# A change to a kernel

A Trainium2 kernel in raw Bass. Each change is traced through the code before it is run; then its result is given, and at the end why.

## The inputs

From the reference program:

~~~python
D_MODEL = 1024
BATCH = 1
SEQ = 1024
DEPTH = 2
NORM_EPS = 1e-6
D_FF = 4 * D_MODEL
QBLK = 128
NEG_INF = -1e30
FORCE_SCORE = 1e4
NUM_BUCKETS = 32
MAX_DISTANCE = 1024
LRU_WIDTH = D_MODEL // 2
LRU_BLOCKS = 8
LRU_BLOCK_DIM = LRU_WIDTH // LRU_BLOCKS
CONV_WIDTH = 4
LRU_C = 8.0
MLA_HEADS = 8
MLA_NOPE = 64
MLA_ROPE = 32
MLA_QK = MLA_NOPE + MLA_ROPE
MLA_V = 64
MLA_Q_RANK = 384
MLA_KV_RANK = 256
ROPE_THETA = 10000.0
HY_SPLITS = (LRU_WIDTH, LRU_WIDTH, MLA_Q_RANK, MLA_KV_RANK, MLA_ROPE)
HY_IN = sum(HY_SPLITS)
HY_OUT = LRU_WIDTH + MLA_HEADS * MLA_V
NSA_HEADS = 16
NSA_GROUPS = 2
NSA_HPG = NSA_HEADS // NSA_GROUPS
NSA_DK = 64
NSA_DV = 64
NSA_KV = NSA_GROUPS * NSA_DK
CMP_BLOCK = 32
CMP_STRIDE = 16
CMP_HIDDEN = 256
SLC_BLOCK = 64
SLC_TOPN = 8
WINDOW = 512
NSA_SPLITS = (NSA_HEADS * NSA_DK,) + (NSA_KV,) * 6 + (3 * NSA_HEADS,)
NSA_IN = sum(NSA_SPLITS)
NSA_OUT = NSA_HEADS * NSA_DV
N_EVEN = (DEPTH + 1) // 2
N_ODD = DEPTH // 2
~~~

The reference program's inputs, by name, type and shape:

~~~text
x: float32 [1, 1024, 1024]
rel_bias: float32 [32, 16]
norm_mix: float32 [2, 1024]
norm_mlp: float32 [2, 1024]
mlp_w1: float32 [2, 1024, 4096]
mlp_w2: float32 [2, 4096, 1024]
hy_w_in: float32 [1, 1024, 1696]
lru_conv_w: float32 [1, 4, 512]
lru_conv_b: float32 [1, 512]
lru_wa: float32 [1, 8, 64, 64]
lru_ba: float32 [1, 8, 64]
lru_wx: float32 [1, 8, 64, 64]
lru_bx: float32 [1, 8, 64]
lru_lambda: float32 [1, 512]
mla_q_norm: float32 [1, 384]
mla_kv_norm: float32 [1, 256]
mla_w_uq: float32 [1, 384, 768]
mla_w_ukv: float32 [1, 256, 1024]
mla_qn_q: float32 [1, 96]
mla_qn_k: float32 [1, 96]
hy_w_out: float32 [1, 1024, 1024]
nsa_w_in: float32 [1, 1024, 1840]
nsa_cmp_pos_k: float32 [1, 32, 64]
nsa_cmp_w1_k: float32 [1, 2048, 256]
nsa_cmp_w2_k: float32 [1, 256, 64]
nsa_cmp_pos_v: float32 [1, 32, 64]
nsa_cmp_w1_v: float32 [1, 2048, 256]
nsa_cmp_w2_v: float32 [1, 256, 64]
nsa_q_norm: float32 [1, 64]
nsa_k_norm: float32 [1, 3, 64]
nsa_w_out: float32 [1, 1024, 1024]
~~~

## The kernel

This version passes the check below. Parts that the changes do not touch are left out, as marked.

~~~python
from contextlib import ExitStack
import concourse.bass as bass
from concourse import mybir
F32 = mybir.dt.float32
F32R = mybir.dt.float32r
ALU = mybir.AluOpType
ACT = mybir.ActivationFunctionType
AX = mybir.AxisListType.X
P = 128
S = 1024
D = 1024
NT = S // P
# ... lines 13 to 50 left out
N_UP = 14
N_DOWN = 14
N_W = N_UP + N_DOWN
SUB_ORDER = (11, 12, 0, 1, 2, 3, 4, 5, 6, 7, 8, 9, 10, 13)
B11, B12, B21, B22 = range(4)
# ... lines 56 to 64 left out
def build_program(nc, xT, pieces, cst, sel, prm, gatew, relx, onehot, w1c, w2c, blkind, out):
    ctx = ExitStack()
    with ctx:
# ... lines 68 to 73 left out
        def at(name, word, shape, dt=F32):
            return nc.alloc_sbuf_tensor_at(name, shape, dt, offset=base + 4 * word)
# ... lines 76 to 128 left out
        RING = [A0 + 8192 + 1024 * i for i in range(4)] + [G0 + 1024 * i for i in range(3)]
        RH = [at("RH%d" % i, o, [P, HALF], F32R) for i, o in enumerate(RING)]
        RL = [at("RL%d" % i, o + HALF, [P, HALF], F32R) for i, o in enumerate(RING)]
# ... lines 132 to 224 left out
        hid_d = dram("hid_d", [N_UP, P, 7, HALF])
# ... lines 226 to 263 left out
            def __init__(self, sem, base):
                self.sem, self.base = sem, base
            def at(self, n):
                return self.sem, self.base + n
        s_raw = Again(l_cv, 12)
        s_shi = Again(l_conv, 4)
        s_slo = Again(l_gate, 8)
        u_add = Again(l_sig, 8)
        u_hi = Again(l_tanh, 4)
        u_lod = Again(l_exp, 4)
        u_lop = Again(l_ix, 4)
        f_up = Again(l_aa, 4)
        f_copy = Again(l_t2, 4)
        f_hid = Again(l_mult, 4)
        f_relu = Again(l_b, 8)
        sq21 = Again(l_scan, 4)
        f_dn = Again(l_done, 4)
        f_ev = Again(m_g, 5)
        f_res = Again(m_hi, 5)
        q_hi = Again(m_lo, 5)
        q_lo = Again(m_rs, 1)
        s_spill = Again(x_in[1], 16)
        f_back = Again(x_in[2], 16)
        p_out = Again(x_in[3], 16)
        p_in = Again(x_in[4], 16)
        u_in = [Again(oh_in, 32), Again(gw_in, 16)]
        f_out = [Again(cst_in, 16), Again(ones_ok, 1)]
        q_in = [Again(b_ready, 7), Again(b_evac, 7)]
        out_done = sem("out_done")
        w_in, t4_in, ki_in = sem("cmp_w_in"), sem("cmp_T4_in"), sem("block_rows_in")
        c_tp, c_mm, c_gelu, c_out, c_sm, c_sd, c_gate = (
            sem("cmp_" + x) for x in "TP mm gelu out small sd gate".split())
        gd_in = sem("gains_in")
        k_sc, k_tr, k_hi, k_lo, k_cp, k_zero = (sem("nsa_k_" + x) for x in "scaled tr hi lo copied zero".split())
        q_zero = sem("q_rows_zero")
        cb_in = sem("cb_in")
        t_st, t_tr, t_hi, t_lo = (sem("q_" + x) for x in "staged T hi lo".split())
        t_sv = [sem("q_saved0"), sem("q_saved1")]
        e_qk, e_add, e_max, e_sub, e_exp, e_norm, e_acc, e_gated, e_tp, e_tpev, e_pv, e_o = (
            sem("c_" + x) for x in "qk add max sub exp norm acc gated tp tpev pv o".split())
        i_tp, i_tpev, i_mm, i_dve, i_mtr, i_mtrev, i_sv = (
            sem("imp_" + x) for x in "tp tpev mm dve mtr mtrev saved".split())
        a_in = [sem("head_q_in0"), sem("head_q_in1")]
        r_in = [sem("head_bias_in0"), sem("head_bias_in1")]
        x_qk, x_max, x_exp, x_ri, x_nm, x_t, x_cpa, x_cpv, x_pv, x_ev = (
            sem("attn_" + x) for x in "qk max exp rinv gated T copy_act copy_dve pv out".split())
        block = ctx.enter_context(nc.Block())
        MLP_UNITS = 2
        T0, T1 = slice(0, HALF), slice(HALF, S)
        U_SIDE = (((U_hi[:, 0:4, T0]), (U_lo[:, 0:4, T0])), (SH[0], SL[0]), (SH[1], SL[1]),
                  (U_hi[:, 4:8, T0], U_lo[:, 4:8, T0]), (SH[2], SL[2]), (U_hi[:, 0:4, T1], U_lo[:, 0:4, T1]),
                  (U_hi[:, 4:8, T1], U_lo[:, 4:8, T1]))
        def sub_tile(b, i):
            if b == 2:
                c, t = ((0, T1), (1, T1), (2, T1), (3, T1), (6, T0), (7, T0), (4, T1))[i]
                return U_hi[:, c, t], U_lo[:, c, t]
            if i in (0, 1, 6):
                c = (2 * i if i < 2 else 4) + b
                return U_hi[:, c, T0], U_lo[:, c, T0]
            k, c = (i - 2) // 2, (i - 2) % 2 * 2 + b
            return SH[k][:, c, :], SL[k][:, c, :]
        def sub_raw(q, i):
            if q < 2:
                return HO[1 - q][:, i, :]
            if q % 2 == 0:
                return RHA[:, i, :] if i < 4 else RHB[:, i - 4, :]
            if i == 0:
                return RHC[:]
            return (U_rawh, U_raw)[(i - 1) // 3][:, 5 + (i - 1) % 3, T1]
        def sub_no(L, q, i):
            return 98 * L + (2 * i + q + 1 if q < 2 else 7 * q + i + 1)
        def sub_free(L, q, i):
            if q < 2:
                return f_up.at(7 * (14 * L + 13) + (1, 1, 2, 2, 3, 3, 4)[i])
            if q == 2:
                return f_up.at(7 * (14 * L + 14))
            return f_dn.at(14 * (14 * L + 2 * ((q - 3) // 2) + 1) + 2 * i + 2)
        def ring_free(L, n, i):
            if n == 0:
                return p_out.at(128 * L + 64 * (i // 4 + 1))
# ... lines 344 to 352 stand in the diff
            if n < N_UP:
                return RAW8[n % 2][:, q // 2 * 4:q // 2 * 4 + 4, q % 2 * P:(q % 2 + 1) * P]
            return RAW[n % 2][:, q, :].rearrange("p (k c) -> p k c", k=2)
        def ring(t, n):
            return t[:].rearrange("p (k c) -> p k c", k=4 if n < N_UP else 2)
        def units_in(L, n):
            return 16 * (14 * L + n // 2 + 1) + 16 * sum(m >= N_UP and m % 2 == n % 2 for m in range(n + 1)) + 16 * 7 * L
        def dram_piece(p):
            return p if p < P_IN1 else p - 4 + MLP_PIECES
        U_BANKS = ((4, 5, 6), (0, 1, 2))
        PROD_BANK = (0, 2, 0, 1, 0, 2, 0)
        D_BANKS = ((2, 3), (0, 1))
        def down_bank(d, i):
            return (D_BANKS[d % 2], (4, 5), (6, 7))[PROD_BANK[i]]
        EV = ((1, 2), (3, 4), (5, 6), (7, 7), (8, 9), (10, 10), (11, 11))
        def index(k, half):
            return 2 * k - 1 + half
        def out_bank(n):
            return n % 8 if n % 8 < 4 else 4 + n % 2
        def bank_user(n):
            return max(m for m in range(-1, n) if m < 0 or out_bank(m) == out_bank(n))
        Z1_BANKS = (0, 1, 2, 4, 5, 6, 7)
        def word(i):
            return i % 4
        def alone(eng):
            eng.sem_inc(waited, 1)
        cos = cs[:, C_ROPE:C_ROPE + 128].rearrange("p (t d) -> p t d", t=NT)
        sin = cs[:, C_ROPE + 128:C_ROPE + 256].rearrange("p (t d) -> p t d", t=NT)
        M_ORDER = (7, 6, 5, 4, 3, 2, 1, 0)
        M_STEP = MH // 2 * NT
        M_ALL = 2 * M_STEP
        M_PREP = ((4, 5), (6,), (7, 0), (1,), (2,), (3,), (), ())
        M_FIRST = (4, 5, 6, 7, 0, 1, 2, 3)
        K_ORDER = (2, 3, 4, 5, 0, 1, 6, 7)
        M_EDGE = [[f(k for k in range(NT) if M_ORDER[k] // 4 == b) for f in (min, max)] for b in range(2)]
        def m_unit(U):
            return U // (2 * NT) * 2 + U % 2, M_ORDER[U // 2 % NT]
        def m_halves(U):
            n = m_unit(U)[1] + 1
            return [(j, 4 * j, min(n, 4 * j + 4)) for j in range(1 + (n > 4))]
        def m_prep_of(s):
            return [(s // NT + 1, j) for j in M_PREP[s % NT] if s // NT + 1 < MH // 2]
        M_SEQ = [("head", 0, j) for j in M_FIRST]
        for s_ in range(M_STEP):
            M_SEQ += [("prob", 2 * s_, j) for j, _, _ in m_halves(2 * s_)]
            M_SEQ += [("head", *x) for x in m_prep_of(s_)]
            M_SEQ += [("prob", 2 * s_ + 1, j) for j, _, _ in m_halves(2 * s_ + 1)]
        M_NO = {x: n for n, x in enumerate(M_SEQ)}
        M_BY = [x[1] % 2 if x[0] == "prob" else x[2] % 2 if x[1] or x[2] < 4 else 0 for x in M_SEQ]
        def m_copied(n):
            return (a_cpa, a_cpv)[M_BY[n]], sum(b == M_BY[n] for b in M_BY[:n + 1])
        def m_last(U):
            return M_NO["prob", U, m_halves(U)[-1][0]]
        SEL, WIN = 0, 1
        STEPS = [x for k in range(NT) for x in ((SEL, NT - 1 - k), (WIN, NT - 1 - k))]
        N_S = len(STEPS)
        N_U = 2 * N_S
        N_STEP = NH // 2 * N_S
        N_ALL = 2 * N_STEP
        def unit(U):
            br, i = STEPS[U // 2 % N_S]
            k0 = 0 if br == SEL else max(i - WB, 0)
            return U // N_U * 2 + U % 2, br, i, k0, i + 1 - k0
        def first_col(nb):
            return P if nb == 5 else 0
        def cmax(hd):
            return sums[:, 8 * (hd % 2):8 * (hd % 2) + 8]
        def high(hd):
            return (QHH2, QHH)[hd // 2 % 2][:, hd % 2]
        def low_mask(hd):
            return (QLM2, QLM)[hd // 2 % 2][:, hd % 2]
        def out_T(b):
            t = ps[:, b, P - 1:P]
            return bass.AP(t.tensor, t.offset, [list(t.ap[0]), [P, 4], [-1, P]])
        def turned_q(rows):
            t = ps[0:rows, 0, P - 1:P]
            return bass.AP(t.tensor, t.offset, [list(t.ap[0]), [P, NT], [-1, P]])
        def mixed(c):
            return ZQ[:, :, c * P:(c + 1) * P]
        def max_on_pool(hd):
            return hd % 2 == 1
        def chunks(U, par=None):
            return sum(1 + (unit(V)[4] > 4) for V in range(U) if par is None or V % 2 == par)
# ... lines 436 to 445 left out
        def mlp_pe(pe, first_units, mm3, piece_read, pieces_read_now, sum_squares, spread, p0, layer):
# ... lines 447 to 481 left out
            def fast_up(u):
                gu = N_UP * layer + u
                for i in range(7):
# ... lines 485 to 502 left out
                    for k in range(4):
                        w = slice(k * P, (k + 1) * P)
                        last = mm3(ps[:, b, :], RH[i][:, w], RL[i][:, w], U_SIDE[i][0][:, k, :], U_SIDE[i][1][:, k, :],
                                   k == 0 and i in (0, 1, 3), k == 3, i not in (0, 1, 3))
                    last.then_inc(f_up.sem, 1)
            def fast_down(d):
                gd, n = N_DOWN * layer + d, N_UP + d
                for i in range(7):
# ... lines 511 to 523 left out
                    for m in range(2):
                        if i in (2, 4, 5, 6):
                            pe.wait_ge(*f_ev.at(11 * gd + EV[(0, 2, 1, 4)[(2, 4, 5, 6).index(i)]][m]))
                        for k in range(2):
                            w = slice(k * 256 + m * P, k * 256 + (m + 1) * P)
                            a_hi, a_lo = sub_tile((d // 2 * 2 + k) % 3, i)
                            last = mm3(ps[:, down_bank(d, i)[m], :], RH[i][:, w], RL[i][:, w], a_hi, a_lo,
# ... lines 531 to 542 left out
            for u in range(N_UP):
                fast_up(u)
            for d in range(N_DOWN):
                fast_down(d)
            pe.wait_ge(*f_ev.at(11 * N_DOWN * (layer + 1)))
            down(0, 0)
            down(1, 1)
        def mlp_act(act, layer):
# ... lines 551 to 566 left out
            def unit_high(n, i):
                w = N_W * L + n
# ... lines 569 to 573 left out
                src = ring(RT[i], n) if i in (1, 2) else quarter(n, (B11, None, None, B21, B12, B22, B11)[i])
                A(ring(RH[i], n), src, ACT.Copy).then_inc(u_hi.sem, 1)
            def put_aside(u, j):
                gu = N_UP * L + u
# ... lines 578 to 581 left out
            def hidden_last(u):
                gu = N_UP * L + u
# ... lines 584 to 612 left out
            for u in range(N_UP):
                for i in range(7):
# ... lines 615 to 619 left out
                    if u == N_UP - 1:
# ... lines 621 to 623 left out
            for d in range(N_DOWN - 1):
                for i in range(7):
                    unit_high(N_UP + d + 1, i)
                    if d + 2 < N_DOWN:
# ... lines 628 to 635 left out
        def mlp_dve(dve, sum_first, norm_steps, layer):
# ... lines 637 to 639 left out
            def comb_sum(j):
                A11, A12, A21, A22 = H[:, 0:4, T0], H[:, 4:8, T0], H[:, 0:4, T1], H[:, 4:8, T1]
                o, x, y, op = ((A22, A21, A22, ALU.add), (A21, A11, A21, ALU.subtract), (A11, A22, A11, ALU.subtract),
                               (A12, A12, A11, ALU.subtract))[j]
# ... lines 644 to 647 left out
            def comb_low(j):
# ... lines 649 to 651 left out
                V_.tensor_tensor(lo, src, hi.bitcast(F32), ALU.subtract).then_inc(s_slo.sem, 1)
            def unit_low(n, i):
                w = N_W * L + n
                dve.wait_ge(*u_hi.at(7 * w + i + 1))
                if i == 2:
                    dve.wait_ge(*u_add.at(4 * w + 4))
                src = ring(RT[i], n) if i in (1, 2) else quarter(n, (B11, None, None, B21, B12)[i])
                V_.tensor_tensor(ring(RL[i], n), src, ring(RH[i], n).bitcast(F32),
                                 ALU.subtract).then_inc(u_lod.sem, 1)
            def hidden_out(u, j):
                gu = N_UP * L + u
# ... lines 663 to 670 left out
                dve.wait_ge(*f_hid.at(10 * gu + 2 * j + 1))
                V_.scalar_tensor_tensor(o, o, 0.0, o, ALU.max, ALU.mult).then_inc(f_hid.sem, 1)
            def hidden_sums(u):
                gu = N_UP * L + u
                t = [HO[u % 2][:, i, :] for i in range(7)]
                dve.wait_ge(*sq21.at(gu + 1))
                dve.wait_ge(*f_hid.at(10 * gu + 6))
                V_.tensor_tensor(t[1], H21[:], t[6], ALU.add).then_inc(f_hid.sem, 1)
                V_.tensor_tensor(t[4], t[0], H21[:], ALU.subtract).then_inc(f_hid.sem, 1)
                dve.wait_ge(*f_hid.at(10 * gu + 7))
                V_.tensor_tensor(t[2], t[1], t[0], ALU.subtract).then_inc(f_hid.sem, 1)
                dve.wait_ge(*f_hid.at(10 * gu + 9))
                V_.tensor_tensor(t[5], t[3], t[2], ALU.subtract).then_inc(f_hid.sem, 1)
            def sub_low(q, i):
                dve.wait_ge(*q_hi.at(sub_no(L, q, i)))
                hi, lo = sub_tile(q % 3, i)
                V_.tensor_tensor(lo, sub_raw(q, i), hi.bitcast(F32), ALU.subtract).then_inc(q_lo.sem, 1)
            def collect(d, i):
                gd = N_DOWN * L + d
                c0, c1 = (4 if i in (1, 2, 4, 5) else 0) + 2 * (d % 2), T1 if i in (1, 4, 6) else T0
                b = down_bank(d, i)
                first = d == 0 and i in (0, 1, 2, 6)
                if i in (0, 1, 2, 4):
                    for m in range(2):
                        o = H[:, c0 + m, c1]
                        dve.wait_ge(*f_dn.at(14 * gd + 2 * i + m + 1))
                        if i == 4:
                            dve.wait_ge(*f_ev.at(11 * gd + EV[1][m]))
                        elif d >= 2:
                            dve.wait_ge(*f_ev.at(11 * (gd - 2) + EV[(3, 4, 5)[i]][m]))
                        if first:
                            V_.tensor_copy(o, ps[:, b[m], :]).then_inc(f_ev.sem, 1)
                        else:
                            V_.tensor_tensor(o, o, ps[:, b[m], :], ALU.add).then_inc(f_ev.sem, 1)
                    return
                o = H[:, c0:c0 + 2, c1]
                dve.wait_ge(*f_dn.at(14 * gd + 2 * i + 2))
                if i < 6:
                    dve.wait_ge(*f_ev.at(11 * gd + (2 if i == 3 else 6)))
                elif d >= 2:
                    dve.wait_ge(*f_ev.at(11 * (gd - 2) + 11))
                if first:
                    V_.tensor_copy(o, ps[:, b[0]:b[0] + 2, :]).then_inc(f_ev.sem, 1)
                else:
                    V_.tensor_tensor(o, o, ps[:, b[0]:b[0] + 2, :], ALU.add).then_inc(f_ev.sem, 1)
            def add_residual(j):
                c = (0, 1, 4, 5)[j]
                dve.wait_ge(*f_back.at(96 * L + (64 if j < 2 else 96)))
                dve.wait_ge(*f_ev.at(11 * (14 * L + 2 * j + 1)))
                V_.tensor_tensor(H[:, c, :], H[:, c, :], RES[j % 2][:], ALU.add).then_inc(f_res.sem, 1)
            def hidden(s, m):
                dve.wait_ge(hh, 8 * L + 4 * s + m + 1)
                V_.tensor_tensor(hid_lo[s][:, m, :], PHR[s][:, m, :], hid_hi[s][:, m, :].bitcast(F32), ALU.subtract
                                 ).then_inc(hl, 1)
            comb_sum(0)
            comb_sum(1)
            comb_sum(2)
            comb_low(0)
            comb_sum(3)
            comb_low(1)
            for i in range(5):
                unit_low(0, i)
            comb_low(2)
            comb_low(3)
            for u in range(N_UP):
                unit_low(u + 1, 0)
                if u:
                    hidden_sums(u - 1)
                if u == N_UP - 1:
                    for i in range(2):
                        sub_low(0, i)
                        sub_low(1, i)
                unit_low(u + 1, 1)
                if u == N_UP - 1:
                    for i in range(2, 4):
                        sub_low(0, i)
                        sub_low(1, i)
                unit_low(u + 1, 2)
                if u == N_UP - 1:
                    for i in range(4, 7):
# ... lines 751 to 759 stand in the diff
                    if d == 0 and i == 1:
                        hidden_sums(N_UP - 1)
                        dve.wait_ge(*stored(L, 13))
                    if d == 1 and i == 0:
                        dve.wait_ge(*f_back.at(96 * L + 64))
# ... lines 765 to 771 stand in the diff
                    if i == 3 and d in (1, 3, 5, 7):
                        add_residual(d // 2)
                    if d == N_DOWN - 1 and i in (4, 5):
                        hidden(0, 2 * (i - 4))
                        hidden(0, 2 * (i - 4) + 1)
                if d + 2 < N_DOWN:
                    sub_low(d + 2, 6)
            for m in range(4):
                hidden(1, m)
            def add_one(n, s, dc):
                cols = slice(s * HALF, (s + 1) * HALF)
                dve.wait_ge(dn_ready, (n + n0) * 8 + dc + 2)
                dve.wait_ge(dn_free, (n + n0) * 8 + dc + 4)
                V_.tensor_tensor(H[:, dc, cols], H[:, dc, cols], ps[:, 4 + dc % 4, :], ALU.add
                                 ).then_inc(dn_free, 1)
            def add(n, s, sum_first=None):
                for dc in range(KC):
                    add_one(n, s, dc)
                    if sum_first and dc:
                        sum_first(2, dc - 1)
            dve.wait_ge(*f_ev.at(11 * N_DOWN * (L + 1)))
            add(MLP_UNITS - 2, 0, None if layer else sum_first)
            if layer:
                add(MLP_UNITS - 1, 1)
            else:
                norm_steps(2, G_MIX1, lambda dc: add_one(MLP_UNITS - 1, 1, dc))
        def mlp_pool(pool, split_one, layer):
            G_ = nc.gpsimd
            L = layer
            def unit_sums(n):
                w = N_W * L + n
                R = [quarter(n, k) for k in range(4)]
                pool.wait_ge(*u_in[n % 2].at(units_in(L, n)))
                pool.wait_ge(*ring_free(L, n, 1))
                G_.tensor_tensor(ring(RT[1], n), R[B12], R[B11], ALU.subtract).then_inc(u_add.sem, 1)
                pool.wait_ge(*u_add.at(4 * w + 1))
                G_.tensor_tensor(R[B12], R[B22], R[B12], ALU.subtract).then_inc(u_add.sem, 1)
                pool.wait_ge(*u_add.at(4 * w + 2))
# ... lines 810 to 826 stand in the diff
                pool.wait_ge(split_hi, p0 + 2 + j + 4)
                G_.tensor_tensor(U_lo[:, 4 * j:4 * j + 4, T1], U_raw[:, 4 * j:4 * j + 4, T1],
                                 U_hi[:, 4 * j:4 * j + 4, T1].bitcast(F32), ALU.subtract).then_inc(ready, 1)
        def mlp_sp(sp, load, layer):
            L = layer
            p0 = (P_MLP0, P_MLP1)[L]
            dma = nc.sync.dma_start
            def spill(half, c):
                cols = (T0, T1)[half]
                sp.wait_ge(o_added, 16 * L + 8 * half + c + 1)
                dma(hm_d[:, c, cols], H[:, c, cols]).then_inc(s_spill.sem, 16)
            def load_plain(j):
                sp.wait_ge(used, p0 + j - 3)
# ... lines 840 to 847 stand in the diff
                d = n - N_UP
                for k in range(2):
                    src = pieces[M_PIECE[L] + 5 + 2 * SUB_ORDER[d // 2 * 2 + k]].rearrange("p (q j c) -> p q j c", q=4, j=2)
                    dma(RAW[n % 2][:, :, k * 256:(k + 1) * 256], src[:, :, d % 2, :]).then_inc(u_in[n % 2].sem, 16)
            def store_plain(s, m):
                sp.wait_ge(sq_ok, (s + MLP_UNITS * L) * 4 + m + 1)
                dma(hp_d[s, :, m, :], PH[s][m][:]).then_inc(p_out.sem, 16)
            def store_hidden(u):
                sp.wait_ge(*f_hid.at(10 * (14 * L + u) + 10))
                dma(hid_d[u], HO[u % 2][:]).then_inc(f_out[u % 2].sem, 16)
            def load_sub(q):
                src = hid_d[SUB_ORDER[q]]
                sp.wait_ge(*stored(L, SUB_ORDER[q]))
                if q >= 4:
                    sp.wait_ge(*q_lo.at(sub_no(L, q - 2, 6)))
                else:
                    sp.wait_ge(*f_up.at(7 * (14 * L + 14)))
                if q % 2 == 0:
                    dma(RHA[:], src[:, 0:4, :]).then_inc(q_in[0].sem, 16)
                    dma(RHB[:], src[:, 4:7, :]).then_inc(q_in[0].sem, 16)
                else:
                    dma(RHC[:], src[:, 0, :]).then_inc(q_in[1].sem, 16)
                    dma(U_rawh[:, 5:8, T1], src[:, 1:4, :]).then_inc(q_in[1].sem, 16)
                    dma(U_raw[:, 5:8, T1], src[:, 4:7, :]).then_inc(q_in[1].sem, 16)
            def load_residual(j):
                if j >= 2:
                    sp.wait_ge(*f_res.at(4 * L + j - 1))
                dma(RES[j % 2][:], hm_d[:, (0, 1, 4, 5)[j], :]).then_inc(f_back.sem, 16)
            for c in range(KC):
                spill(0, c)
            sp.wait_ge(*s_spill.at(128 * (2 * L + 1)))
            spill(1, 0)
            spill(1, 1)
            load_plain(0)
            spill(1, 2)
            spill(1, 3)
            load_plain(1)
            for c in range(4, KC):
                spill(1, c)
            sp.wait_ge(x_lo, KC + L * KC)
            load_unit(0)
            for m in range(4):
                store_plain(0, m)
            sp.wait_ge(*p_out.at(128 * L + 64))
            for m in range(4):
                store_plain(1, m)
            sp.wait_ge(used, p0 + 2)
            load_unit(1)
            for u in range(N_UP):
                load_unit(u + 2)
                if u and u - 1 < 11:
                    store_hidden(u - 1)
            load_sub(2)
            load_sub(3)
            store_hidden(13)
            load_unit(N_UP + 2)
            sp.wait_ge(*q_lo.at(sub_no(L, 1, 6)))
            sp.wait_ge(*stored(L, 13))
            for c in (2, 6):
                dma(H[:, c:c + 2, :], hm_d[:, c:c + 2, :]).then_inc(f_back.sem, 16)
            load_residual(0)
            load_residual(1)
            for d in range(N_DOWN):
                if d and N_UP + d + 2 < N_W:
                    load_unit(N_UP + d + 2)
                if d == 3:
                    load_residual(2)
                if d == 5:
                    load_residual(3)
                if d + 4 < N_DOWN:
                    load_sub(d + 4)
            sp.wait_ge(*q_lo.at(98 * (L + 1)))
            sp.wait_ge(*f_dn.at(14 * (14 * L + 12)))
            for j in range(2):
                dma(U_raw[:, 4 * j:4 * j + 4, T1], pieces[M_PIECE[L] + 1 + 2 * j].rearrange("p (c n) -> p c n", c=4)).then_inc(p_in.sem, 16)
            sp.wait_ge(*p_out.at(128 * (L + 1)))
            for s in range(2):
                dma(PHR[s][:], hp_d[s]).then_inc(p_in.sem, 16)
        SP_COUNT = 27
        Z0 = 28
        ZE = 28
        def z0_freed(n):
            c, half = n // 2, n % 2
            if c < 4:
                return z_scaled, n + 1
            if c < 10:
                return z_evac, 2 * (c - 4) + half + 1
            return z_evac, 12 + 4 * (c - 10) + half + 1
        Z1_UNITS = 30
        N_SQ1 = 3 * NT
        XL0 = KC
        HD0 = 3 * NT
        @block.sync
        def _(sp):
            def load(t, p):
                if isinstance(t, int) and 4 * t + p < 4:
                    pass
                else:
                    sp.wait_ge(used, t * 4 + (p - 3))
                nc.sync.dma_start(W_raw[:, p % 4, :], pieces[t * 4 + dram_piece(p), :, :]).then_inc(loaded[p % 4], 16)
            for p, piece in enumerate((0, 1, 4, 5, 6, 2, 3, 7, 8, 9, 10, 11)):
                if p >= 4:
                    sp.wait_ge(used, p - 3)
                if p == 1:
                    for k in (2, 3, 4):
                        c0, c1 = X_PARTS[k]
                        if k < 4:
                            sp.wait_ge(x_in[k - 2], 16)
                        nc.sync.dma_start(H[:, c0:c1, :], xT[:, c0:c1, :]).then_inc(x_in[k], 16)
                    nc.sync.dma_start(oh[:], onehot[:, :]).then_inc(oh_in, 16)
                    nc.sync.dma_start(rel[:], relx[:, :]).then_inc(oh_in, 16)
                    nc.sync.dma_start(cs[:], cst[:, :]).then_inc(cst_in, 16)
                    nc.sync.dma_start(gains[0:DK, :], prm[0:DK, G_Q1:G_Q1 + 4]).then_inc(gd_in, 16)
                    nc.sync.dma_start(gains[DK:P, :], prm[0:DK, G_Q1:G_Q1 + 4]).then_inc(gd_in, 16)
                    nc.sync.dma_start(gw[:], gatew[:, :, :, :]).then_inc(gw_in, 16)
                    for k in (2, 4):
                        sp.wait_ge(x_in[k], 16)
                nc.sync.dma_start(W_raw[:, p % 4, :], pieces[piece, :, :]).then_inc(loaded[p % 4], 16)
            sp.wait_ge(a_pv, M_STEP)
            sp.wait_ge(a_max, M_ALL)
            for p in (12, 13):
# ... lines 969 to 976 stand in the diff
                    load(t, P_IN1 + j)
            nc.sync.dma_start(cs[:, C_REV:C_ROPE + 256], sel[:, :]).then_inc(const_in, 16)
            nc.sync.dma_start(blk_d[:, :, :], blkind[:, :, :]).then_inc(ki_in, 16)
            def load_w1(kv):
                sp.wait_ge(used, P_KC1 + 1 + kv)
                for k in range(2 * kv, 2 * kv + 2):
                    nc.sync.dma_start(W1C[k][:], w1c[:, kv, 8 * (k % 2):8 * (k % 2) + 8, :]).then_inc(w_in, 16)
            load_w1(0)
            sp.wait_ge(z_evac, 2 * NT + 4 + ZE)
            sp.wait_ge(h_red, 2 * NT + HD0)
            for kv in range(2):
                for g in range(NG):
                    rows = slice(DK * g, DK * (g + 1))
                    j = 2 * (1 - kv) + g
                    nc.sync.dma_start(T4[0:DK, j, :], KCV[rows, kv, :]).then_inc(t4_in, 16)
                    nc.sync.dma_start(T4[DK:P, j, 0:S - 1], KCV[rows, kv, 1:S]).then_inc(t4_in, 16)
            sp.wait_ge(w_in, 32)
            load_w1(1)
            sp.wait_ge(w_in, 64)
            sp.wait_ge(c_tp, 2)
            nc.sync.dma_start(W2C[:], w2c[:, :, :, :]).then_inc(w_in, 16)
            sp.wait_ge(z_evac, Z1_UNITS + ZE)
            sp.wait_ge(b_out, 48)
            for b in range(P // 16):
                src = ec_d[0:1, 0:1, b:b + 1]
                nc.sync.dma_start(CB[16 * b:16 * b + 16].rearrange("p g h n -> p (g h) n")[:, :, 0:63],
                                  bass.AP(src.tensor, src.offset, [[70, 16], [1120, NH], [1, 63]])).then_inc(cb_in, 16)
            sp.wait_ge(k_lo, 4)
            sp.wait_ge(ki_in, 16)
            nc.sync.dma_start(KS2[DK:DK + NSEL, :, :].bitcast(F32), blk_d[:, :, :]).then_inc(ki_in, 16)
            sp.wait_ge(c_out, 1)
            def load_bias(hd):
                k = hd // 2 % 2
                if hd >= 4:
                    sp.wait_ge(x_max, (hd // 2 - 1) * N_U)
                src = es_d[hd:hd + 1, :]
                src = bass.AP(src.tensor, src.offset, [[1, P], [1, S]])
                nc.sync.dma_start((RSB, RSB2)[k][:, hd % 2, :], src).then_inc(r_in[k], 16)
                src = ew_d[hd:hd + 1, :]
                src = bass.AP(src.tensor, src.offset, [[1, P], [1, RW]])
                nc.sync.dma_start(RWB[:, hd % 4, :], src).then_inc(r_in[k], 16)
            def load_q(hd):
                k = hd // 2 % 2
                if hd >= 4:
                    sp.wait_ge(x_qk, (hd // 2 - 1) * N_U)
                nc.sync.dma_start(high(hd)[0:DK].bitcast(F32), qh_d[hd]).then_inc(a_in[k], 16)
                nc.sync.dma_start(high(hd)[DK:P].bitcast(F32), qh_d[hd]).then_inc(a_in[k], 16)
                nc.sync.dma_start(low_mask(hd)[0:DK].bitcast(F32), ql_d[hd]).then_inc(a_in[k], 16)
                nc.sync.dma_start(low_mask(hd)[DK:DK + NSEL].bitcast(F32), mk_d[hd // HPG]).then_inc(a_in[k], 16)
            def save_mask(g):
                sp.wait_ge(i_mtrev, g + 1)
                nc.sync.dma_start(mk_d[g], MT16[g][:]).then_inc(i_sv, 16)
            load_bias(0)
            load_bias(1)
            for hd in range(NH):
                sp.wait_ge(t_hi, hd + 1)
                nc.sync.dma_start(qh_d[hd], QHH[0:DK, hd % 2, :].bitcast(F32)).then_inc(t_sv[hd % 2], 16)
                sp.wait_ge(t_lo, hd + 1)
                nc.sync.dma_start(ql_d[hd], QLM[0:DK, hd % 2, :].bitcast(F32)).then_inc(t_sv[hd % 2], 16)
                if hd == 13:
                    save_mask(0)
                    sp.wait_ge(i_sv, 16)
                    for k in range(2):
                        sp.wait_ge(t_sv[k], 32 * 6)
                    sp.wait_ge(k_zero, 2)
                    load_q(0)
                    load_q(1)
            sp.wait_ge(e_qk, NH)
            for k in range(2):
                sp.wait_ge(t_sv[k], 32 * (NH // 2))
            load_q(2)
            load_q(3)
            sp.wait_ge(e_add, NH)
            load_bias(2)
            load_bias(3)
            save_mask(1)
            sp.wait_ge(i_sv, 32)
            for p in range(P_OUT1, P_OUT1 + 2):
                load(0, p)
            for hd in range(4, NH):
# ... lines 1057 to 1064 left out
        def _(pool):
# ... lines 1066 to 1072 left out
            def split_low(t, p):
                k = p % 4
                pool.wait_ge(split_hi, t * 4 + (p + 4))
                nc.gpsimd.tensor_tensor(W_lo[:, k, :], W_raw[:, k, :], W_hi[:, k, :].bitcast(F32), ALU.subtract
# ... lines 1077 to 1099 left out
            for k in range(4):
# ... lines 1101 to 1103 left out
                m = nc.gpsimd.tensor_tensor(W_lo[:, 0, cols], W_raw[:, 0, cols], W_hi[:, 0, cols].bitcast(F32), ALU.subtract)
# ... lines 1105 to 1134 left out
            for U in range(M_ALL):
# ... lines 1136 to 1142 left out
                if U == 4 * NT + 1:
                    pool.wait_ge(split_hi, P_OUT0 + 4)
                    nc.gpsimd.tensor_tensor(W_lo[:, P_OUT0 % 4, :], W_raw[:, P_OUT0 % 4, :], W_hi0[:].bitcast(F32), ALU.subtract
# ... lines 1146 to 1195 left out
            def below_max(hd):
                pool.wait_ge(e_max, hd + 1)
                p = PC[hd % 5][:]
                nc.gpsimd.tensor_tensor(p, p, cmax(hd).unsqueeze(2).to_broadcast([P, NT, NCMP]), ALU.subtract).then_inc(e_sub, 1)
# ... lines 1200 to 2189 left out
        def _(dve):
# ... lines 2191 to 2216 left out
            def low(k, half, c):
                q, cols = index(k, half), slice(half * HALF, (half + 1) * HALF)
                dve.wait_ge(n_hi, KC * q + c + 1)
                V_.tensor_tensor(U_lo[:, c, cols], NU[1][:, c % 2, :] if k == 2 else H[:, c, cols], U_hi[:, c, cols].bitcast(F32),
                                 ALU.subtract).then_inc(n_lo, 1)
# ... lines 2222 to 2304 left out
            for c in range(KC):
                dve.wait_ge(n_hi, c + 1)
                V_.scalar_tensor_tensor(U_lo[:, c, :], H[:, c, :], pr[:, G_MIX0 + c:G_MIX0 + c + 1],
                                        U_hi[:, c, :].bitcast(F32), ALU.mult, ALU.subtract).then_inc(n_lo, 1)
# ... lines 2309 to 2393 left out
            for c in range(KVC):
                dve.wait_ge(m_hi, c + 1)
                V_.tensor_tensor(kvl_lo[:, c, :], kvlat[:, c, :], kvl_hi[:, c, :].bitcast(F32), ALU.subtract
# ... lines 2397 to 2420 left out
            V_.tensor_tensor(k1, k1, t2, ALU.subtract).then_inc(m_krope, 1)
# ... lines 2422 to 2426 left out
            for c in range(QRC):
                dve.wait_ge(m_hi, KVC + c + 1)
                V_.tensor_tensor(ql_lo[:, c, :], qlat[:, c, :], ql_hi[:, c, :].bitcast(F32), ALU.subtract
# ... lines 2430 to 2449 left out
            def q_finish(k, part):
# ... lines 2451 to 2478 left out
                else:
                    dve.wait_ge(q_nrm, 8 * k + 6)
                    V_.tensor_tensor(X1, X1, t2, ALU.subtract).then_inc(q_nrm, 1)
# ... lines 2482 to 2522 left out
            def mix_low(c):
                dve.wait_ge(x_hi, K_ORDER.index(c) + 1)
                V_.tensor_tensor(U_lo2[:, c - 6, :] if c >= 6 else U_lo[:, c, :], lr[:, c, :] if c < 4 else MIX[:, c - 4, :], U_hi[:, c, :].bitcast(F32),
                                 ALU.subtract).then_inc(x_lo, 1)
            def weight_low(j):
                k, cols = (P_OUT0 + 1) % 4, slice(j * HALF, (j + 1) * HALF)
                dve.wait_ge(split_hi, P_OUT0 + 5)
                m = V_.tensor_tensor(W_lo[:, k, cols], W_raw[:, k, cols], W_hi[:, k, cols].bitcast(F32), ALU.subtract)
# ... lines 2531 to 2622 left out
            def key_low(n):
# ... lines 2624 to 2627 left out
                V_.scalar_tensor_tensor(stack[DK:P, g, cols], ps[DK:P, 4 + n % 4, :], gains[DK:P, 2 + j:3 + j],
                                        hi[DK:P, g, cols].bitcast(F32), ALU.mult, ALU.subtract).then_inc(k_lo, 1)
            def q_low(hd):
# ... lines 2631 to 2634 left out
                V_.scalar_tensor_tensor(QLM[0:DK, hd % 2, :].rearrange("p (t n) -> p t n", t=NT), turned_q(DK), q_gain8[0:DK],
                                        QHH[0:DK, hd % 2, :].rearrange("p (t n) -> p t n", t=NT).bitcast(F32),
                                        ALU.mult, ALU.subtract).then_inc(t_lo, 1)
# ... lines 2638 to 2665 left out
            V_.scalar_tensor_tensor(CKS[DK:P, :, 0:NCMP], ps[DK:P, 6, 0:P].rearrange("p (g n) -> p g n", g=NG)[:, :, 0:NCMP],
                                    gains[DK:P, 1:2], CK2[DK:P, :, 0:NCMP].bitcast(F32), ALU.mult, ALU.subtract
                                    ).then_inc(k_lo, 1)
            def cmp_bias(hd):
# ... lines 2670 to 2681 left out
                V_.scalar_tensor_tensor(p, bank(2, 2).rearrange("p (t n) -> p t n", t=NT)[:, :, g * DK:g * DK + NCMP], -1.0, cb,
                                        ALU.mult, ALU.subtract).then_inc(e_add, 1)
# ... lines 2684 to 2771 left out
            for c in range(KC):
                dve.wait_ge(x_hi, c + 1 + XL0)
                V_.tensor_tensor(U_lo[:, c, :].rearrange("p (t n) -> p t n", t=NT), mixed(c),
                                 U_hi[:, c, :].rearrange("p (t n) -> p t n", t=NT).bitcast(F32), ALU.subtract).then_inc(x_lo, 1)
# ... lines 2776 to 2894 left out
~~~

## The check

Each version is built for the chip and then run in the instruction-level simulator with its race detector on. The run must end, and the outputs must be finite and agree with the reference within bounds. A version can fail by a data race, a semaphore race, a deadlock, NaN or inf, wrong values, a read of memory that it has not written, or a refusal by the build. The simulator fills memory that was never written with NaN and refuses most reads of bytes that still belong to an earlier tile.

## Change 1, to the kernel above

~~~diff
--- before.py
+++ after.py
@@ -344,9 +344,14 @@
             if n <= N_UP:
                 return f_up.at(7 * (14 * L + n - 1) + i + 1)
             return f_dn.at(14 * (14 * L + n - 15) + 2 * i + 2)
+        def n_low(n):
+            return 5 if n < N_UP else 3
+        def low_sum(L, n):
+            return sum(n_low(m) for m in range(N_W)) * L + sum(n_low(m) for m in range(n))
         def unit_ready(L, n, i):
             w = N_W * L + n
-            return u_lod.at(5 * w + i + 1) if i < 5 else u_lop.at(2 * w + i - 4)
+            x = n_low(n)
+            return u_lod.at(low_sum(L, n) + i + 1) if i < x else u_lop.at(7 * w - low_sum(L, n) + i + 1 - x)
         def stored(L, u):
             return f_out[u % 2].at(16 * (6 * L + (5 if u == 13 else u // 2) + 1))
         def quarter(n, q):
@@ -751,9 +756,11 @@
                         sub_low(0, i)
                         sub_low(1, i)
                 hidden_out(u, 0)
-                unit_low(u + 1, 3)
+                if u + 1 < N_UP:
+                    unit_low(u + 1, 3)
                 hidden_out(u, 1)
-                unit_low(u + 1, 4)
+                if u + 1 < N_UP:
+                    unit_low(u + 1, 4)
                 hidden_out(u, 2)
             for d in range(N_DOWN):
                 for i in range(7):
@@ -765,7 +772,7 @@
                     if d in (2, 4, 6, 8) and i == 0:
                         dve.wait_ge(*f_res.at(4 * L + d // 2))
                     collect(d, i)
-                    if 1 <= i <= 5 and d + 1 < N_DOWN:
+                    if 1 <= i <= 3 and d + 1 < N_DOWN:
                         unit_low(N_UP + d + 1, i - 1)
                     if i and d + 2 < N_DOWN:
                         sub_low(d + 2, i - 1)
@@ -810,17 +817,17 @@
                 pool.wait_ge(*ring_free(L, n, 2))
                 G_.tensor_tensor(ring(RT[2], n), R[B12], R[B11], ALU.add).then_inc(u_add.sem, 1)
                 pool.wait_ge(*u_add.at(4 * w + 3))
-                pool.wait_ge(*u_lod.at(5 * w + 1))
+                pool.wait_ge(*u_lod.at(low_sum(L, n) + 1))
                 G_.tensor_tensor(R[B11], R[B21], ring(RT[2], n), ALU.subtract).then_inc(u_add.sem, 1)
                 pool.wait_ge(*u_add.at(4 * w + 4))
             def unit_low(n, i):
                 w = N_W * L + n
                 pool.wait_ge(*u_hi.at(7 * w + i + 1))
-                G_.tensor_tensor(ring(RL[i], n), quarter(n, (B22, B11)[i - 5]), ring(RH[i], n).bitcast(F32), ALU.subtract
+                G_.tensor_tensor(ring(RL[i], n), quarter(n, (B21, B12, B22, B11)[i - 3]), ring(RH[i], n).bitcast(F32), ALU.subtract
                                  ).then_inc(u_lop.sem, 1)
             for n in range(N_W):
                 unit_sums(n)
-                for i in range(5, 7):
+                for i in range(n_low(n), 7):
                     unit_low(n, i)
             p0 = (P_MLP0, P_MLP1)[L]
             for j in range(2):
@@ -840,8 +847,8 @@
                 dma(W_raw[:, (p0 + j) % 4, :], pieces[M_PIECE[L] + 2 * j]).then_inc(loaded[(p0 + j) % 4], 16)
             def load_unit(n):
                 if n >= 2:
-                    sp.wait_ge(*u_lod.at(5 * (N_W * L + n - 1)))
-                    sp.wait_ge(*u_lop.at(2 * (N_W * L + n - 1)))
+                    sp.wait_ge(*u_lod.at(low_sum(L, n - 1)))
+                    sp.wait_ge(*u_lop.at(7 * (N_W * L + n - 1) - low_sum(L, n - 1)))
                 if n < N_UP:
                     dma(RAW8[n % 2][:], pieces[M_PIECE[L] + 4 + 2 * n].rearrange("p (k c) -> p k c", k=KC)).then_inc(u_in[n % 2].sem, 16)
                     return
@@ -969,8 +976,8 @@
                 load(0, p)
             mlp_sp(sp, load, 0)
             sp.wait_ge(hl, 2 + 8)
-            sp.wait_ge(*u_lod.at(5 * N_W))
-            sp.wait_ge(*u_lop.at(2 * N_W))
+            sp.wait_ge(*u_lod.at(low_sum(1, 0)))
+            sp.wait_ge(*u_lop.at(7 * N_W - low_sum(1, 0)))
             sp.wait_ge(*f_res.at(4))
             with sp.Fori(0, 2) as t:
                 for j in range(4):
~~~

### Trace

1. Hunks in order.
 - Hunk 1 adds `n_low` (5 for n < 14, else 3) and `low_sum`, and recasts `unit_ready` on `u_lod` and `u_lop`.
 - Hunk 2 stops DVE lows 3 and 4 when u + 1 = 14.
 - Hunk 3 narrows the DVE down-phase condition to `1 <= i <= 3`.
 - Hunk 4 (Pool) recounts the `u_lod` wait before the fourth sum, widens the source tuple to `(B21, B12, B22, B11)[i - 3]`, and starts the loop at `n_low(n)`. It touches RL[3], RL[4], RH[3], RH[4] and the RAW quarters.
 - Hunk 5 recounts the two waits in `load_unit`.
 - Hunk 6 recounts the SP waits after layer 0.

2. DVE increments of `u_lod`.
 - Before the loop, `for i in range(5): unit_low(0, i)` gives 5.
 - Trips u = 0 to 12 do unit u + 1 with five lows, so units 0 to 13 give 70.
 - Trip u = 13 does unit 14 with lows 0, 1, 2, reaching 73.
 - In the down loop, d = 0 at i = 1, 2, 3 does unit 15, lows 0 to 2 (76). The last is d = 12, unit 27, reaching 112. At d = 13 the guard `d + 1 < N_DOWN` is false.
 - `low_sum(1, 0)` = 14·5 + 14·3 = 112, which agrees.

3. Pool increments of `u_lop`.
 - Units 0 to 13 run i = 5, 6 for 28; units 14 to 27 run i = 3 to 6 for 56. The total is 84 = 7·28 − 112.
 - Each (unit, piece) pair has exactly one producer: pieces 3 and 4 of a down unit are absent from DVE and present on Pool, and none is done twice.

4. `unit_ready` by hand.
 - L = 0, n = 13, i = 5: `7*91 // 7`-style arithmetic is not needed; w = 13, 7·13 − 65 + 6 − 5 = 27, the first Pool low of unit 13.
 - n = 14, i = 2: 70 + 3 = 73, matching step 2.
 - n = 14, i = 3: 98 − 70 + 4 − 3 = 29, the first low of unit 14 on Pool.
 - n = 27, i = 6: 189 − 109 + 7 − 3 = 84, the last.
 - L = 1, n = 0, i = 0: 112 + 1; i = 5: 196 − 112 + 6 − 5 = 85. Both continue the layer 0 counts. No threshold exceeds what is produced.

5. Does Pool take the right source for each piece? The old DVE tuple was `(B11, None, None, B21, B12)[i]`, and ACT's list is `(B11, None, None, B21, B12, B22, B11)[i]`. The new tuple gives 3 → B21, 4 → B12, 5 → B22, 6 → B11. For up units only 5 and 6 are drawn, at tuple indices 2 and 3. ACT and Pool therefore split the same quarter.

6. B12 is rewritten by Pool's second sum, and B11 by its fourth. Does Pool's low 4 see the same B12 as ACT? `unit_sums(n)` precedes the lows on Pool and ends with `pool.wait_ge(*u_add.at(4 * w + 4))`, so the sums have completed before the lows. The only printed writer of B12 after that is the next load, covered in step 8.
 The original B11 must be read by ACT and by DVE low 0 before the fourth sum. That wait is now `low_sum(L, n) + 1`: 71 for unit 14, which is exactly DVE low 0 of unit 14, and 74 for unit 15. Closed.

7. Writes into RL[3] and RL[4] by a different engine. Could Pool overwrite them while PE still reads the previous unit?
 - Pool waits `u_hi.at(7 * w + i + 1)`, the count of ACT's high part of the same piece.
 - ACT must already hold RH[i] free from PE, and `ring_free` for n = 15 names `f_dn.at(14 * (n - 15) + 2 * i + 2)`, PE's last product of that piece. The lines in `unit_high` that wait there are left out.
 - The printed old DVE low had no ring wait of its own either, only `u_hi`. Replacing the waiting engine does not change the increment that is awaited.
 - The earlier writer of RL[3] at n = 14 is DVE for unit 13. PE consumes that through `unit_ready` before releasing the slot, so write-after-write is ordered through PE. Layer 1's unit 0 reverses the two writers and passes through the same release.

8. RAW reuse. `load_unit(16)` overwrites RAW[0] of unit 14. Its waits are `u_lod` at `low_sum(0, 15)` = 73 and `u_lop` at 105 − 73 = 32, which is 28 + 4, all Pool lows of unit 14. `load_unit(15)` waits 70 and 28, all of units 0 to 13. `load_unit(27)` waits `low_sum(0, 26)` = 106 and 182 − 106 = 76 = 28 + 48. Every low waits its own high, so ACT's reads are covered too.

9. Removed DVE instructions took their `u_hi` waits along. Does a later DVE operation lean on them? `collect` has its own `f_dn` and `f_ev` waits, `sub_low` waits `q_hi`, `hidden` waits `hh`, and `add_residual` waits `f_back` and `f_ev`. The `u_add.at(4 * w + 4)` wait sits at i == 2, which stays on DVE.

10. Another engine could have used a later DVE semaphore as proof that lows 3 and 4 were finished. The SP tail waits `q_lo.at(98 * (L + 1))` and `f_dn.at(14 * (14 * L + 12))` before loading U_raw and PHR. The first used to imply DVE lows through unit 26; it now omits Pool's lows 3 and 4 of unit 26, reading RAW[0]. It never covered Pool's lows 5 and 6 of that unit, which read the other quarters of RAW[0]. Trouble needs an overlay on just quarters B21 or B12; the allocation lines are left out, so this stays a small residue.

11. Can the new order cycle? Pool already waited for `u_hi` of pieces 5 and 6 before `unit_sums(n + 1)`. Those are later counts on the same semaphore than pieces 3 and 4, so Pool waits for nothing new before unit n + 1. PE's piece 3 of unit n needs Pool low 3, which needs that unit's sums, DVE low 0 and the ACT high. The DVE lows of unit n are issued in the previous d trip, ahead of `collect` for unit n. For d = 0, unit 14's lows come from trip u = 13. No cycle appears.

12. Operand legality: Pool subtracts SBUF fp32 into an F32R SBUF ring, the same form as its pieces 5 and 6. No PSUM is involved, and the Trainium skill's PSUM page bars GpSimd only from PSUM. Each Pool low reads RAW partitions written by DMA or by sums awaited through `u_add`, and RH written by ACT behind `u_hi`. The rule on cross-core reads in the skill's GPSIMD page is not engaged.

13. After layer 0, SP waits 112 and 84, both reached. Any left-out wait still using the old factors 5 or 2 cannot be seen.

14. Weighing: counts, sources, slot release and reload all agree. The riskiest new access is Pool's write of RL[3] and RL[4], closed by `pool.wait_ge(*u_hi.at(7 * w + i + 1))` with `unit_ready` on PE. The forecast is that the version passes, with residual doubt over unseen overlays and waits.

Verdict before the run: it passes the check (chance of passing: 86 in 100).

### Result

The version passed the check. It also gave the right result on a Trainium2 chip.

## Why change 1 passed

A near version deadlocked:

~~~text
DeadlockException: Deadlock detected!
simulate(): machine quiescent with 16 timeline(s) still parked — deadlock:
  core 0 I-1849: parked on SemWait { wait: SyncWait { sync_type: semaphore, id: 102, ant_name: Some("piece_loaded2"), wait_mode: sem_ge_reg, wait_value: None, wait_reg: Some("Pool_tmp_1846") }, receive_overhead_ns: 8 }
  core 0 I-20395: parked on SemWait { wait: SyncWait { sync_type: semaphore, id: 128, ant_name: Some("norm_ms"), wait_mode: sem_ge_imm, wait_value: Some(5), wait_reg: None }, receive_overhead_ns: 8 }
[cut]
~~~

From that version to this one:

~~~diff
--- before.py
+++ after.py
@@ -977,6 +977,6 @@
             mlp_sp(sp, load, 0)
             sp.wait_ge(hl, 2 + 8)
-            sp.wait_ge(*u_lod.at(5 * N_W))
-            sp.wait_ge(*u_lop.at(2 * N_W))
+            sp.wait_ge(*u_lod.at(low_sum(1, 0)))
+            sp.wait_ge(*u_lop.at(7 * N_W - low_sum(1, 0)))
             sp.wait_ge(*f_res.at(4))
             with sp.Fori(0, 2) as t:
~~~

The easiest place to break is the SP tail after `mlp_sp(sp, load, 0)`. DVE now does five lows for units 0 to 13 and three for units 14 to 27, so layer 0 raises `u_lod` by 70 + 42 = 112, and Pool raises `u_lop` by 28 + 56 = 84. The passing version waits `u_lod.at(low_sum(1, 0))` and `u_lop.at(7 * N_W - low_sum(1, 0))`, which are exactly 112 and 84.

The near version kept `u_lod.at(5 * N_W)`, or 140. Layer 0 stops at 112, and layer 1 cannot supply the other 28, because it lies behind the weight loads that SP issues after this wait. The rule comes from the code: a wait must not ask for more increments than occur before the waiting engine has to move on.

The message fits: a wait on `piece_loaded2` with a Pool register is parked, as a consumer of a load never issued would be; one on `norm_ms`, whose producer is not printed, is parked too. The SP wait itself is in no uncut line, so this link is likely. Its other stale wait, `u_lop.at(2 * N_W)` or 56, asks for less than the 84 produced; that one alone was not run.

Elsewhere `unit_ready`, `load_unit` and Pool's fourth sum all draw on `low_sum`, so their thresholds follow the new split.

The trace in hindsight. The forecast was right. Steps 2, 3 and 13 decided it: 112 and 84 are produced, and SP waits for 112 and 84.

Step 7 is false where it says layer 1's unit 0 "passes through the same release": for n = 0 `ring_free` returns `p_out.at(128 * L + 64 * (i // 4 + 1))`, not an `f_up` or `f_dn` count.

Step 7 also leaned on left-out lines of `unit_high`, and step 10 left the overlay open. Step 13 left unseen waits with the old factors open. The pass shows no fault there in the simulator run, and the chip gave the right result.

To carry over. When work that increments a semaphore moves from one engine to another, recompute every wait on both engines' semaphores, including the one after the loop on a third engine, and compare each with the total produced before that point.
